# A change to a kernel

A Trainium2 kernel in raw Bass. Each change is traced through the code before it is run; then its result is given, and at the end why.

## The inputs

From the reference program:

~~~python
D_MODEL = 2048
BATCH = 1
SEQ = 256
DEPTH = 1
DEC_BATCH = 8
DEC_SEQ = 4
PAST_LEN = 1024
PAGE_SIZE = 128
MLSTM_HEADS = 8
MLSTM_DH = 128
MLSTM_W = MLSTM_HEADS * MLSTM_DH
MLSTM_CHUNK = 64
MOBA_HEADS = 8
MOBA_DH = 128
MOBA_W = MOBA_HEADS * MOBA_DH
MOBA_BLOCK = 256
MOBA_TOPK = 3
MOBA_QCHUNK = 32
N_MEM = 256
XATTN_HEADS = 4
XATTN_DH = 128
XATTN_W = XATTN_HEADS * XATTN_DH
D_FF = -(-8 * D_MODEL // (3 * 256)) * 256
NORM_EPS = 1e-6
IN_SPLITS = (MLSTM_W, MLSTM_W, MLSTM_W, MLSTM_W, 2 * MLSTM_HEADS, MOBA_W, MOBA_W, MOBA_W, D_MODEL, D_MODEL)
IN_WIDTH = sum(IN_SPLITS)
IN_OFFSETS = tuple(sum(IN_SPLITS[:i + 1]) for i in range(len(IN_SPLITS) - 1))
kernel_name = 'hybrid_mlstm_moba_xattn_decode_step'
~~~

The reference program's inputs, by name, type and shape:

~~~text
x_prompt: float32 [1, 256, 2048]
x_sample: float32 [8, 4, 2048]
cache_k: float32 [1, 80, 128, 8, 128]
cache_v: float32 [1, 80, 128, 8, 128]
cache_mem_k: float32 [1, 8, 256, 4, 128]
cache_mem_v: float32 [1, 8, 256, 4, 128]
state_C: float32 [1, 8, 8, 128, 128]
state_n: float32 [1, 8, 8, 128]
state_m: float32 [1, 8, 8]
page_table: int32 [8, 8]
mem_prompt: float32 [1, 256, 2048]
norm_mix: float32 [1, 2048]
w_in: float32 [1, 2048, 11280]
b_if: float32 [1, 16]
mh_gain: float32 [1, 1024]
w_proj_m: float32 [1, 1024, 2048]
w_proj_a: float32 [1, 1024, 2048]
w_out: float32 [1, 2048, 2048]
norm_xattn: float32 [1, 2048]
norm_mem: float32 [1, 2048]
w_xq: float32 [1, 2048, 512]
w_xk: float32 [1, 2048, 512]
w_xv: float32 [1, 2048, 512]
w_xo: float32 [1, 512, 2048]
norm_ffn: float32 [1, 2048]
w_ffn_gate: float32 [1, 2048, 5632]
w_ffn_up: float32 [1, 2048, 5632]
w_ffn_down: float32 [1, 5632, 2048]
norm_final: float32 [2048]
~~~

## The kernel

This version passes the check below. Parts that the changes do not touch are left out, as marked.

~~~python
import numpy as np
import concourse.bass as bass
from concourse import mybir
from contextlib import ExitStack
F32 = mybir.dt.float32
F32R = mybir.dt.float32r
I32 = mybir.dt.int32
ACT = mybir.ActivationFunctionType
ALU = mybir.AluOpType
AX = mybir.AxisListType.X
ds = bass.ds
P = 128
# ... lines 13 to 16 left out
NT = TP + NS
# ... lines 18 to 79 left out
class Phase:
# ... lines 81 to 93 left out
    def slot(self, u):
        return self.slots[u]
# ... lines 96 to 103 left out
    def conv(self, i, c):
        return i * self.convs + (self.conv0 + c)
    def half(self, c):
        return (self.conv0 + c) % 2
    def bank(self, t):
        return (self.tile0 + t) % 2
    def evacs(self, i, t):
        return i * (self.tiles // 2) + (self.tile0 + t) // 2
# ... lines 112 to 134 left out
def build(nc, a, o):
# ... lines 136 to 153 left out
    p_up, p_dn = [], []
    for _ in range(2):
        p_up.append(Phase(plan, FH // 2, [two] * 2, 4, 4))
        p_dn.append(Phase(plan, 8, [two] * 2, 4, 2))
    ctx = ExitStack()
    with ctx:
# ... lines 160 to 292 left out
        ctxh, ctxl = [at(f"c_ctx_{n}", [P, XH, NT], free0 + i * 4 * XH * NT, F32R) for i, n in enumerate(("hi", "lo"))]
# ... lines 294 to 302 left out
        fg, fe, fa = [put(f"f_{n}", [P, 2, NT]) for n in ("g", "e", "a")]
        fr, fms, fu, fsum = [put(f"f_{n}", [P, NT]) for n in ("r", "ms", "u", "sum")]
# ... lines 305 to 312 left out
        G = B[0:2]
# ... lines 314 to 321 left out
        hi_ready, gemm_done = sems("", "hi_ready gemm_done")
        evac_done = [sem(f"evac_done{b}") for b in range(2)]
        x_in = [sem(f"x_rows_in{t}") for t in range(3)]
        x0_step, x0_even, x0_odd, x0_hi, x0_lo = sems("x0_", "step_done scaled_even scaled_odd hi lo")
        x0_ss, x0_ms, x0_ln, x0_exp, x0_r, x0_diag, x0_rows, x0_copied = range(3, 11)
        tp_done, tp_even, tp_odd, gains_t, gains_set = sems("", "tp_done tp_even_copied tp_odd_copied gains_transposed gains_set")
        sq_ready, sq_used, ms_ready, ln_ready, r_ready, nh_ready, xn_ready = sems(
            "norm_", "squares_summed sum_spread ms_ready ln_ready r_ready hi_ready xn_ready")
# ... lines 330 to 353 left out
        (c_kvt, c_kvc, c_out, c_step, c_pv, c_sc, c_st, c_rows, c_sstep, c_spv, c_ctx, c_chi, c_clo, c_xo) = sems("c_",
# ... lines 355 to 358 left out
        f_a, f_hi, f_lo, f_g, f_e, f_sqs, f_squ = sems("f_", "a_ready hi lo gate_scaled gate_exponents squares squares_added")
# ... lines 360 to 367 left out
        def src256(s, j):
            return raw[s][:].rearrange("p (k c) -> p k c", c=256)[:, :, j * P:(j + 1) * P]
# ... lines 370 to 380 left out
        def pa_src(j):
            return src256(p_pa.slot(j // 2), j % 2)[:, 0:H]
# ... lines 383 to 385 left out
        def _(sp):
# ... lines 387 to 398 left out
            def ml(i, first=False):
                for u, part in enumerate((2, 0, 1, 3)):
                    load(p_ml, i, u, full(p_ml, u), unit("w_in", i + part * 4))
                    if first and u == 0:
# ... lines 403 to 427 left out
            def k_pages(b, first=False):
                for r in range(4):
                    if first:
# ... lines 431 to 503 left out
            for f in range(2):
                with sp.Fori(0, FH // 2) as i:
                    load(p_up[f], i, 0, full(p_up[f], 0), unit("w_ffn_gate", i + f * (FH // 2)))
                    load(p_up[f], i, 1, full(p_up[f], 1), unit("w_ffn_up", i + f * (FH // 2)))
# ... lines 508 to 519 left out
        def _(gp):
# ... lines 521 to 616 left out
            for m in range(KT):
                gp.wait_ge(evac_done[p_wo.bank(m % 4)], p_wo.evacs(m // 4, m % 4) + 1)
# ... lines 619 to 626 left out
            pc.run(nc.gpsimd.tensor_tensor(fsum[:], fsq[:, 0, :], fsq[:, 1, :], ALU.add))
            nc.gpsimd.engine_nop().then_inc(f_squ, 2)
            for m in range(2, KT):
                gp.wait_ge(f_sqs, m + 1)
                pc.sync()
                pc.run(nc.gpsimd.tensor_tensor(fsum[:], fsum[:], fsq[:, m % 4, :], ALU.add))
# ... lines 633 to 635 left out
            gp.wait_ge(gemm_done, p_dn[1].conv(0, 0))
# ... lines 637 to 644 left out
        def _(act):
            ac = Chain(act, ach)
            def hi(ph, i, u, c, src):
                act.wait_ge(landed[ph.slot(u)], ph.landed(i, u))
                wait(act, gemm_done, ph.conv(i, c - 1))
                nc.scalar.activation(like(wh[ph.half(c)], src), src, ACT.Copy).then_inc(hi_ready, 1)
# ... lines 651 to 682 left out
            hi(p_gate, 0, 0, 0, gate_src)
            hi(p_ml, 0, 0, 0, src256(p_ml.slot(0), 0))
# ... lines 685 to 689 left out
            def gates_out():
                act.wait_ge(params_in, PARAMS)
                act.wait_ge(gemm_done, 1)
                nc.scalar.activation(gT[:], G[0][0:16, 0:NT], ACT.Identity, bias=bif[:]).then_inc(evac_done[0], 1)
# ... lines 694 to 705 left out
            def mo_evac(i, t):
                u, hh = t // 2, t % 2
                act.wait_ge(gemm_done, p_mo.conv(i, t + 1))
                src = G[p_mo.bank(t)]
                nc.scalar.activation((av, aq, ak)[u][:, hh, :], src[:, 0:NT], ACT.Copy,
                                     scale=SCALE if u == 1 else 1.0).then_inc(evac_done[p_mo.bank(t)], 1)
            def ml_evac(i, t):
                u, hh = t // 2, t % 2
                act.wait_ge(gemm_done, p_ml.conv(i, t + 1))
                src = G[p_ml.bank(t)][:, 0:NT]
# ... lines 716 to 719 left out
                ins.then_inc(evac_done[p_ml.bank(t)], 1)
# ... lines 721 to 754 left out
            def ml_body(i, gemm, attn):
                for j in range(8):
                    if gemm:
                        if attn or j:
                            hi(p_ml, i, j // 2, j, src256(p_ml.slot(j // 2), j % 2))
# ... lines 760 to 763 left out
                    if not gemm and j < 6:
                        hi(p_mo, 0, j // 2, j, src256(p_mo.slot(j // 2), j % 2))
# ... lines 766 to 819 left out
            def mo_body(i, gemm, attn):
                for j in range(6):
                    if gemm and attn:
                        hi(p_mo, i, j // 2, j, src256(p_mo.slot(j // 2), j % 2))
                        if j >= 2:
                            mo_evac(i, j - 2)
                    if not gemm and j == 2:
                        hi(p_gm, 0, 0, 0, src256(p_gm.slot(0), 0))
# ... lines 828 to 836 left out
            def gate_evac(ph, i, t, dst=None):
                act.wait_ge(gemm_done, ph.conv(i, t + 1))
                nc.scalar.activation(sg[:, t:t + 1, :] if dst is None else dst, G[ph.bank(t)][:, 0:NT].unsqueeze(1), ACT.Exp, scale=-1.0).then_inc(evac_done[ph.bank(t)], 1)
            def pm_hi(b, j):
                act.wait_ge(pm_landed, b * 16 + 16)
                wait(act, gemm_done, p_gm.conv(b, 1 + j))
                nc.scalar.activation(like(wh[p_gm.half(2 + j)], pm_src(j)), pm_src(j), ACT.Copy).then_inc(hi_ready, 1)
            def gm_hi(i, j):
                hi(p_gm, i, 0, j, src256(p_gm.slot(0), j))
            def gg_hi(i, j):
                hi(p_gg, i, 0, j, src256(p_gg.slot(0), j))
# ... lines 848 to 902 left out
            def pa_hi(i, j):
                hi(p_pa, i, j // 2, j, pa_src(j))
# ... lines 905 to 912 left out
            for q in range(4):
                act.wait_ge(x_u, 4 * q + 5)
                a_copy(xh[:, 4 * q:4 * q + 4, :], U2[:, 4 * q:4 * q + 4, :]).then_inc(x_uhi, 1)
                if q == 2:
                    hi(p_wo, 0, 0, 0, src256(p_wo.slot(0), 0))
                    hi(p_wo, 0, 0, 1, src256(p_wo.slot(0), 1))
            for j in range(2, 4):
                hi(p_wo, 0, j // 2, j, src256(p_wo.slot(j // 2), j % 2))
            for j in range(4):
                hi(p_wo, 1, j // 2, j, src256(p_wo.slot(j // 2), j % 2))
            def g_hi(dst, src, gain, k):
                nc.scalar.activation(dst[:, k, :], src[:, k, :], ACT.Copy, scale=gains[:, gain + k:gain + k + 1]).then_inc(nh_ready, 1)
            def root(q, ms, u, r):
                act.wait_ge(ms_ready, q)
                nc.scalar.activation(u[:], ms[:], ACT.Ln).then_inc(ln_ready, 1)
                act.wait_ge(ln_ready, q)
                nc.scalar.activation(r[:], u[:], ACT.Exp, scale=-0.5).then_inc(r_ready, 1)
            def tile_hi(ph, j):
                hi(ph, 0, j // 2, j, src256(ph.slot(j // 2), j % 2))
            def q_hi(c):
                for j in range(4):
                    act.wait_ge(evac_done[p_wo.bank(j)], p_wo.evacs(c, j) + 1)
# ... lines 935 to 937 left out
            for j in range(4):
                hi(p_wo, 2, j // 2, j, src256(p_wo.slot(j // 2), j % 2))
                for k in range(4 * j, 4 * j + 4):
                    g_hi(mxh, memT, 32, k)
            for j in range(4):
                hi(p_wo, 3, j // 2, j, src256(p_wo.slot(j // 2), j % 2))
                if j == 2:
                    root(1, mms, mu, mr)
# ... lines 946 to 951 left out
            root(2, qms, qu, qr)
# ... lines 953 to 961 left out
            tile_hi(p_mv, 1)
            act.wait_ge(c_step, c_x)
            for h in range(XH):
                for r in range(2):
                    last = nc.scalar.activation(xP[:, h, r, :], xP[:, h, r, :], ACT.Exp, bias=xmx[:, h, r:r + 1], accum_out=xsm[:, h, r:r + 1])
                last.then_inc(c_exp, 1)
                if h == 0:
                    tile_hi(p_mv, 2)
            act.wait_ge(c_sstep, c_sx)
            for u in range(2):
                last = nc.scalar.activation(xDP[:, u, :], xDP[:, u, :], ACT.Exp, bias=smx[:, u:u + 1], accum_out=ssm[:, u:u + 1])
            last.then_inc(c_sstep, 1)
            tile_hi(p_mv, 3)
            act.wait_ge(c_sstep, c_spt)
            a_copy(xPTs[:], B[7][:].rearrange("p (m c) -> p m c", c=P)).then_inc(c_sstep, 1)
            act.wait_ge(c_step, c_ptr)
            for h in range(XH):
                last = a_copy(xPT[:, h, :], B[2 + h][:])
            last.then_inc(c_step, 1)
            tok_out(mVt, 2)
            tok_out(mVt, 3)
            hi(p_xo, 0, 0, 0, xo_src(0))
            for q in range(2):
                act.wait_ge(c_ctx, 2 + q)
                a_copy(ctxh[:, 2 * q:2 * q + 2, :], octx[:, 2 * q:2 * q + 2, :]).then_inc(c_chi, 1)
            def xg_hi(c):
                for k in range(4 * c, 4 * c + 4):
                    act.wait_ge(c_xo, k + 1)
                    g_hi(xh, xT, 48, k)
            def xg_square(c):
                for k in range(4 * c, 4 * c + 4):
                    wait(act, f_squ, k - 3)
                    nc.scalar.activation(fsq[:, k % 4, :], xT[:, k, :], ACT.Square).then_inc(f_sqs, 1)
            for j in range(1, 5):
                if j < 4:
                    hi(p_xo, 0, j // 2, j, xo_src(j))
                if j >= 2:
                    xg_hi(j - 2)
                    xg_square(j - 2)
            hi(p_up[0], 0, 0, 0, src256(p_up[0].slot(0), 0))
            hi(p_up[0], 0, 0, 1, src256(p_up[0].slot(0), 1))
            xg_hi(3)
            xg_square(3)
            act.wait_ge(c_out, 64)
            root(3, fms, fu, fr)
            def up_evac(f, i, t):
                ph = p_up[f]
                act.wait_ge(f_g, i * 2 + (t + 1 + f * FH))
                nc.scalar.activation(fe[:, t, :], fg[:, t, :], ACT.Exp, scale=-1.0).then_inc(f_e, 1)
            def up_hi(f, i):
                act.wait_ge(f_a, i * 2 + (2 + f * FH))
                a_copy(fah[:, ds(i * 2, 2), :], fa[:]).then_inc(f_hi, 1)
            def up_body(f, i, first):
                for j in range(4):
                    if j > 1 or f or not first:
                        hi(p_up[f], i, j // 2, j, src256(p_up[f].slot(j // 2), j % 2))
                    if j == 2 and not first:
                        up_hi(f, i - 1)
                    if j >= 2:
                        up_evac(f, i, j - 2)
            for f in range(2):
                up_body(f, 0, True)
                with act.Fori(1, FH // 2) as i:
                    up_body(f, i, False)
                def dn_hi(i, j):
                    hi(p_dn[f], i, j // 2, j, src256(p_dn[f].slot(j // 2), j % 2)[:, 0:FU])
                dn_hi(0, 0)
                up_hi(f, FH // 2 - 1)
                for j in range(1, 4):
                    dn_hi(0, j)
                if f == 0:
                    with act.Fori(1, 8) as i:
                        for j in range(4):
                            dn_hi(i, j)
            def y_square(i):
                wait(act, y_sq, i)
                for t in range(3):
                    act.wait_ge(y_ev, 3 * i + (t + 1))
                    rows_ = (P, P, NS)[t]
                    last = nc.scalar.activation(B[5 + t][0:rows_, 0:256], B[2 + t][0:rows_, 0:256], ACT.Square,
                                                accum_out=yss[0:rows_, t, ds(i, 1)])
                last.then_inc(y_sq, 1)
            for j in range(4):
                dn_hi(1, j)
            with act.Fori(2, 8) as i:
                for j in range(4):
                    dn_hi(i, j)
                    if j == 1:
                        y_square(i - 2)
            y_square(6)
            y_square(7)
            act.wait_ge(y_step, y_ms)
            nc.scalar.activation(yu[:], yms[:], ACT.Ln).then_inc(y_step, 1)
            act.wait_ge(y_step, y_ln)
            nc.scalar.activation(yr[:], yu[:], ACT.Exp, scale=-0.5).then_inc(y_step, 1)
            act.wait_ge(y_step, y_r)
            act.wait_ge(y_ev, 24)
            for q in range(2):
                cols = slice(q * (D // 2), (q + 1) * (D // 2))
                nc.scalar.activation(yout[:, 1, cols], yout[:, 1, cols], ACT.Copy, scale=yr[:, 1:2]).then_inc(y_act, 1)
        @block.vector
        def _(dve):
            dc = Chain(dve, dch)
            def lo(ph, i, u, c, src):
                dve.wait_ge(hi_ready, ph.conv(i, c + 1))
                nc.vector.tensor_tensor(like(wl[ph.half(c)], src), src, like(wh[ph.half(c)], src).bitcast(F32),
                                        ALU.subtract).then_inc(slot_read[ph.slot(u)], 1)
# ... lines 1069 to 1097 left out
            nc.vector.tensor_copy(gains[:], G[0][:, 0:88]).then_inc(gains_set, 1)
            nc.vector.tensor_copy(n0T[:], G[1][:, 0:64]).then_inc(gains_set, 1)
# ... lines 1100 to 1108 left out
            for m in range(KT // 2):
# ... lines 1110 to 1113 left out
                if m == 3:
                    lo(p_gate, 0, 0, 0, gate_src)
# ... lines 1116 to 1120 left out
            nc.vector.engine_nop().then_inc(xn_ready, 4)
            lo(p_ml, 0, 0, 0, src256(p_ml.slot(0), 0))
# ... lines 1123 to 1150 left out
            def ml_arow(p):
                dve.wait_ge(m_mem, 2)
                for hh in range(2):
                    dve.wait_ge(evac_done[p_ml.bank(2 + hh)], p_ml.evacs(p, 2 + hh) + 1)
# ... lines 1155 to 1167 left out
            def ml_attn(p, j):
# ... lines 1169 to 1202 left out
                if j == 2:
# ... lines 1204 to 1217 left out
                    dve.wait_ge(evac_done[p_ml.bank(7)], p_ml.evacs(p, 7) + 1)
                    dve.wait_ge(evac_done[p_ml.bank(6)], p_ml.evacs(p, 6) + 1)
# ... lines 1220 to 1271 left out
            def ml_body(i, gemm, attn):
                if attn:
                    ml_arow(i - 1)
                for j in range(8):
                    if gemm and not attn:
                        first_step(j)
                    if gemm and (attn or j):
                        lo(p_ml, i, j // 2, j, src256(p_ml.slot(j // 2), j % 2))
                    if not gemm and j < 6:
                        lo(p_mo, 0, j // 2, j, src256(p_mo.slot(j // 2), j % 2))
# ... lines 1282 to 1320 left out
            def mo_body(i, gemm):
                for j in range(6):
                    if gemm:
                        lo(p_mo, i, j // 2, j, src256(p_mo.slot(j // 2), j % 2))
                    elif j == 3:
                        lo(p_gm, 0, 0, 0, src256(p_gm.slot(0), 0))
# ... lines 1327 to 1336 left out
            def gate_sig(ph, i, t, dst):
                dve.wait_ge(evac_done[ph.bank(t)], ph.evacs(i, t) + 1)
# ... lines 1339 to 1347 left out
            def um(i, j):
                dve.wait_ge(gemm_done, p_gm.conv(i, 3 + j))
                nc.vector.tensor_tensor(U[:, ds(i * 2 + j, 1), :], G[p_gm.bank(2 + j)][:, 0:NT].unsqueeze(1), sg[:, j:j + 1, :],
                                        ALU.mult).then_inc(evac_done[p_gm.bank(2 + j)], 1)
            def gm_lo(i, j):
                lo(p_gm, i, 0, j, src256(p_gm.slot(0), j))
            def gg_lo(i, j):
                lo(p_gg, i, 0, j, src256(p_gg.slot(0), j))
            def pm_lo(b, j):
                dve.wait_ge(hi_ready, p_gm.conv(b, 3 + j))
# ... lines 1358 to 1448 left out
            def pa_lo(i, j):
                lo(p_pa, i, j // 2, j, pa_src(j))
# ... lines 1451 to 1474 left out
            def pa_tail(i, j):
                dve.wait_ge(gemm_done, p_pa.conv(i, 1 + j))
                dve.wait_ge(x_u, i * 4 + (j + 1))
                dc.run(nc.vector.tensor_tensor(ut[:], G[p_pa.bank(j)][:, 0:NT].unsqueeze(1), gates[:, ds(i * 4 + j, 1), :], ALU.mult))
                nc.vector.engine_nop().then_inc(evac_done[p_pa.bank(j)], 1)
                dc.sync()
                nc.vector.tensor_tensor(U2[:, ds(i * 4 + j, 1), :], U[:, ds(i * 4 + j, 1), :], ut[:], ALU.add).then_inc(x_u, 1)
            def pa_body(i, first):
                for j in range(4):
                    if j > 1 or not first:
# ... lines 1485 to 1487 left out
                    elif not first:
# ... lines 1489 to 1502 left out
            lo(p_wo, 0, 0, 0, src256(p_wo.slot(0), 0))
            u_lo(3)
            dve.wait_ge(x_back, 16 * 8)
            def add_to_x(ph, i, t, conv, m):
                dve.wait_ge(gemm_done, ph.conv(i, conv + 1))
                nc.vector.tensor_tensor(xT[:, m, :], xT[:, m, :], G[ph.bank(t)][:, 0:NT].unsqueeze(1), ALU.add).then_inc(evac_done[ph.bank(t)], 1)
            def wo_body(i, first):
                for j in range(4):
                    if j or not first:
                        lo(p_wo, i, j // 2, j, src256(p_wo.slot(j // 2), j % 2))
                    if j >= 2:
                        add_to_x(p_wo, i, j - 2, j - 2, ds(i * 4 + (j - 2), 1))
                    elif not first:
                        add_to_x(p_wo, i - 1, j + 2, j + 2, ds(i * 4 + (j - 2), 1))
            wo_body(0, True)
            for j in range(4):
                lo(p_wo, 1, j // 2, j, src256(p_wo.slot(j // 2), j % 2))
                add_to_x(p_wo, (0, 1)[j // 2], (j + 2) % 4, (j + 2) % 4, ds(2 + j, 1))
            def g_lo(dst, src, gain, high, n, c):
# ... lines 1522 to 1525 left out
                last.then_inc(xn_ready, 1)
            def mean(q, ms, n):
                dve.wait_ge(sq_used, q)
                nc.vector.tensor_scalar(ms[:], B[2][:, 0:n], 1.0 / D, EPS, ALU.mult, ALU.add).then_inc(ms_ready, 1)
            def newton(q, ms, u, r):
                dve.wait_ge(r_ready, q)
                dve.wait_ge(ms_ready, q)
                dc.run(nc.vector.tensor_tensor(u[:], r[:], r[:], ALU.mult))
                dc.sync()
                dc.run(nc.vector.tensor_tensor(u[:], u[:], ms[:], ALU.mult))
                dc.sync()
                dc.run(nc.vector.tensor_scalar(u[:], u[:], -0.5, 1.5, ALU.mult, ALU.add))
                dc.sync()
                dc.run(nc.vector.tensor_tensor(r[:], r[:], u[:], ALU.mult))
                dc.sync()
            def tile_lo(ph, j):
                lo(ph, 0, j // 2, j, src256(ph.slot(j // 2), j % 2))
            def kv_evac(ph, dst, t):
                dve.wait_ge(gemm_done, ph.conv(0, t + 1))
                nc.vector.tensor_tensor(dst[:, t, :], G[ph.bank(t)][:, 0:MEM], mr[:], ALU.mult).then_inc(evac_done[ph.bank(t)], 1)
            def q_evac(t):
                dve.wait_ge(gemm_done, p_xq.conv(0, t + 1))
                nc.vector.scalar_tensor_tensor(xq[:, t, :], G[p_xq.bank(t)][:, 0:NT], SCALE, qr[:], ALU.mult, ALU.mult).then_inc(evac_done[p_xq.bank(t)], 1)
            for j in range(4):
                lo(p_wo, 2, j // 2, j, src256(p_wo.slot(j // 2), j % 2))
                add_to_x(p_wo, (1, 2)[j // 2], (j + 2) % 4, (j + 2) % 4, ds(6 + j, 1))
                g_lo(mxl, memT, 32, mxh, 0, j)
            for j in range(4):
                lo(p_wo, 3, j // 2, j, src256(p_wo.slot(j // 2), j % 2))
                add_to_x(p_wo, (2, 3)[j // 2], (j + 2) % 4, (j + 2) % 4, ds(10 + j, 1))
                if j == 1:
                    mean(1, mms, MEM)
                if j == 3:
                    newton(1, mms, mu, mr)
            for j in range(4):
# ... lines 1561 to 1565 left out
                if j == 3:
                    mean(2, qms, NT)
# ... lines 1568 to 1573 left out
            newton(2, qms, qu, qr)
# ... lines 1575 to 1579 left out
            for t in (2, 3):
                dve.wait_ge(evac_done[p_xq.bank(t)], p_xq.evacs(0, t) + 1)
# ... lines 1582 to 1604 left out
            p_norm(0)
            p_norm(1)
            dve.wait_ge(c_sc, 1)
            dc.run(nc.vector.tensor_copy(xDP[:], B[6][:].rearrange("p (u c) -> p u c", c=MEM)))
            dc.sync()
            dc.run(nc.vector.reduce_max(smx[:], xDP[:], AX))
            dc.sync()
            nc.vector.tensor_scalar(smx[:], smx[:], -1.0, None, ALU.mult).then_inc(c_sstep, 1)
            tile_lo(p_mv, 2)
            p_norm(2)
            dve.wait_ge(c_sstep, c_sp)
            dc.run(nc.vector.reciprocal(ssm[:], ssm[:]))
            dc.sync()
            nc.vector.tensor_tensor(xDP[:], xDP[:], ssm[:].unsqueeze(2).broadcast_to([P, 2, MEM]), ALU.mult).then_inc(c_sstep, 1)
            p_norm(3)
            tile_lo(p_mv, 3)
            kv_evac(p_mv, mvT, 2)
            kv_evac(p_mv, mvT, 3)
            for u in range(2):
                dve.wait_ge(c_spv, u + 1)
                nc.vector.tensor_copy(xrow[:, u, :], B[6 + u][:]).then_inc(c_st, 1)
            for u in range(2):
                dve.wait_ge(c_rows, u + 1)
                for h in range(XH):
                    last = nc.vector.tensor_copy(octx[:, h, TP + 16 * u:TP + 16 * u + 16].rearrange("p (b t) -> p b t", t=TS),
                                                 B[4 + u][:, h * P:(h + 1) * P].rearrange("p (b c) -> p b c", c=NS)[:, :, h * TS:(h + 1) * TS])
            last.then_inc(c_ctx, 1)
            for q in range(2):
                dve.wait_ge(c_pv, q + 1)
                nc.vector.tensor_copy(octx[:, 2 * q:2 * q + 2, 0:TP], B[6 + q][:].rearrange("p (h c) -> p h c", c=TP)).then_inc(c_ctx, 1)
                dve.wait_ge(c_chi, q + 1)
                nc.vector.tensor_tensor(ctxl[:, 2 * q:2 * q + 2, :], octx[:, 2 * q:2 * q + 2, :],
                                        ctxh[:, 2 * q:2 * q + 2, :].bitcast(F32), ALU.subtract).then_inc(c_clo, 1)
            def xo_add(c):
                for m in range(4):
                    if m < 3:
                        dve.wait_ge(c_xm, 3 * c + m + 1)
                    else:
                        dve.wait_ge(gemm_done, p_xo.conv(0, c + 1))
                    nc.vector.tensor_tensor(xT[:, 4 * c + m, :], xT[:, 4 * c + m, :], B[4 * (c % 2) + m][:, 0:NT], ALU.add).then_inc(c_xo, 1)
            def xg_lo(c):
# ... lines 1646 to 1665 stand in the diff
                dc.sync()
                dc.run(nc.vector.reciprocal(fe[:, t, :], fe[:, t, :]))
                dc.sync()
                dc.run(nc.vector.tensor_tensor(fg[:, t, :], fg[:, t, :], fe[:, t, :], ALU.mult))
                dc.sync()
                dc.run(nc.vector.tensor_tensor(fg[:, t, :], fg[:, t, :], fr[:], ALU.mult))
                dc.sync()
            def up_mul(f, i, t):
                dve.wait_ge(gemm_done, p_up[f].conv(i, t + 3))
                nc.vector.tensor_tensor(fa[:, t, :], fg[:, t, :], G[p_up[f].bank(t + 2)][:, 0:NT], ALU.mult).then_inc(f_a, 1)
                nc.vector.engine_nop().then_inc(evac_done[p_up[f].bank(t + 2)], 1)
            def up_lo(f, i):
                dve.wait_ge(f_hi, i + (1 + f * (FH // 2)))
                nc.vector.tensor_tensor(fal[:, ds(i * 2, 2), :], fa[:], fah[:, ds(i * 2, 2), :].bitcast(F32), ALU.subtract).then_inc(f_lo, 1)
            def up_body(f, i, first):
# ... lines 1681 to 1696 stand in the diff
                    dc.loop(i - 1, 8)
                    up_body(f, i, False)
                dc.end(FH // 2 - 1)
                ph = p_dn[f]
                up_mul(f, FH // 2 - 1, 0)
                lo(ph, 0, 0, 0, src256(ph.slot(0), 0)[:, 0:FU])
                up_mul(f, FH // 2 - 1, 1)
                up_lo(f, FH // 2 - 1)
                def dn_body(i, first):
                    for j in range(4):
                        if j or not first:
                            lo(ph, i, j // 2, j, src256(ph.slot(j // 2), j % 2)[:, 0:FU])
                        if j < 2 and not first:
                            add_to_x(ph, i - 1, j, j + 2, ds(i * 2 + (j - 2), 1))
                dn_body(0, True)
                if f == 0:
                    with dve.Fori(1, 8) as i:
                        dn_body(i, False)
                    add_to_x(ph, 7, 0, 2, ds(14, 1))
                    lo(p_up[1], 0, 0, 0, src256(p_up[1].slot(0), 0))
                    add_to_x(ph, 7, 1, 3, ds(15, 1))
                dve.wait_ge(f_lo, (f + 1) * (FH // 2))
            def y_tile(i, j):
                dve.wait_ge(gemm_done, ph.conv(i, j + 3))
                wait(dve, y_t, i)
                nc.vector.tensor_tensor(ytile[:, j:j + 1, :], xT[:, ds(i * 2 + j, 1), :], G[ph.bank(j + 2)][:, 0:NT].unsqueeze(1),
                                        ALU.add).then_inc(y_x, 1)
                nc.vector.engine_nop().then_inc(evac_done[ph.bank(j + 2)], 1)
            def y_copy(i):
                dve.wait_ge(y_t, i + 1)
                for t in range(3):
                    rows_ = (P, P, NS)[t]
                    nc.vector.tensor_tensor(yout[0:rows_, t, ds(i * 256, 256)], B[2 + t][0:rows_, 0:256],
                                            gbc[0:rows_, ds(i * 256, 256)], ALU.mult).then_inc(y_ev, 1)
            def y_body(i, copy):
                for j in range(4):
                    lo(ph, i, j // 2, j, src256(ph.slot(j // 2), j % 2)[:, 0:FU])
                    if j < 2:
                        y_tile(i - 1, j)
                    if copy and j == 1:
                        y_copy(i - 2)
            dve.wait_ge(gemm_done, ph.conv(0, 0))
            nc.vector.memset(yss[:], 0.0)
# ... lines 1740 to 1767 left out
        def _(pe):
            mm = nc.tensor.matmul
            def tile(ph, i, u, c, t, n=NT, x_sem=None, x0=0, x=None):
                tile_hi(ph, i, u, c, t, n, x_sem, x0, x)
                tile_lo(ph, i, u, c, t, n, x)
            def tile_hi(ph, i, u, c, t, n=NT, x_sem=None, x0=0, x=None):
                half, bank = ph.half(c), ph.bank(t)
                rh, rl = x or (xh, xl)
                out = G[bank][:, 0:n]
                pe.wait_ge(hi_ready, ph.conv(i, c + 1))
                wait(pe, evac_done[bank], ph.evacs(i, t))
                for k in range(KT):
                    if x_sem and k % 4 == 0:
                        pe.wait_ge(x_sem, x0 + k // 4 + 1)
                    mm(out, wh[half][:, k, :], rh[:, k, 0:n], start=k == 0, stop=False)
                    mm(out, wh[half][:, k, :], rl[:, k, 0:n], start=False, stop=False)
            def tile_lo(ph, i, u, c, t, n=NT, x=None):
                s, half, out = ph.slot(u), ph.half(c), G[ph.bank(t)][:, 0:n]
# ... lines 1786 to 1789 left out
                last.then_inc(gemm_done, 1)
# ... lines 1791 to 1814 left out
            tr(G[0][:, 0:88], grow[:])
            tr(G[1][:, 0:64], n0raw[:]).then_inc(gains_t, 1)
# ... lines 1817 to 1824 left out
            gate_out, ml_out = G[p_gate.bank(0)][0:2 * H, 0:NT], G[p_ml.bank(0)][:, 0:NT]
# ... lines 1826 to 1836 left out
            last.then_inc(gemm_done, 1)
# ... lines 1838 to 1840 left out
            last.then_inc(gemm_done, 1)
            pe.wait_ge(const_in, 16)
            def first_step(j):
                if j == 0:
                    pe.wait_ge(evac_done[0], 1)
# ... lines 1846 to 1869 left out
            def ml_attn(p, j):
                if j == 0:
                    pe.wait_ge(evac_done[p_ml.bank(5)], p_ml.evacs(p, 5) + 1)
                    pe.wait_ge(evac_done[p_ml.bank(4)], p_ml.evacs(p, 4) + 1)
# ... lines 1874 to 1934 left out
            def ml_body(i, gemm, attn):
                for j in range(8):
# ... lines 1937 to 1944 left out
                    if gemm and j == 4:
                        pe.wait_ge(evac_done[p_ml.bank(0)], p_ml.evacs(i, 0) + 1)
                        pe.wait_ge(evac_done[p_ml.bank(1)], p_ml.evacs(i, 1) + 1)
# ... lines 1948 to 1956 left out
            def mo_attn(p, j):
                if j == 1:
                    pe.wait_ge(evac_done[p_mo.bank(0)], p_mo.evacs(p, 0) + 1)
                    pe.wait_ge(evac_done[p_mo.bank(1)], p_mo.evacs(p, 1) + 1)
                    rows((B[4], B[5]), av, 0).then_inc(a_vtr, 1)
                if j == 2:
                    pe.wait_ge(evac_done[p_mo.bank(4)], p_mo.evacs(p, 4) + 1)
                    pe.wait_ge(evac_done[p_mo.bank(5)], p_mo.evacs(p, 5) + 1)
# ... lines 1965 to 2003 left out
            pe.wait_ge(evac_done[p_mo.bank(5)], p_mo.evacs(3, 5) + 1)
            pe.wait_ge(a_kc, 4)
            def half_tile(ph, i, c, rh, rl, read, at_least):
                half, out, bank = ph.half(c), G[ph.bank(c)][:, 0:NT], ph.bank(c)
                pe.wait_ge(hi_ready, ph.conv(i, 1 + c))
                wait(pe, evac_done[bank], ph.evacs(i, c))
# ... lines 2010 to 2015 left out
                last.then_inc(gemm_done, 1)
# ... lines 2017 to 2056 left out
                    last = one(out[m], PTown[:, 2 * TS * m:2 * TS * m + 2 * TS], own[:, m], start=False)
                last.then_inc(d_pv, 1)
            def rows_t(b):
                pe.wait_ge(d_va, b + 1)
                for j in range(2):
                    last = tr(B[5][:, j * P:(j + 1) * P], hrow[:, j * P:(j + 1) * P])
                last.then_inc(d_ht, 1)
            def attended(ph, b, i0, i1, between):
                scores(b)
                tile(ph, i0, 0, 1, 1)
                between(i0)
                tile_hi(ph, i1, 0, 0, 0)
                p_transposes(b)
                tile_lo(ph, i1, 0, 0, 0)
                values(b)
                tile_hi(ph, i1, 0, 1, 1)
                rows_t(b)
                tile_lo(ph, i1, 0, 1, 1)
                between(i1)
            def nothing(i):
                pass
            def first_half(b, last):
                attended(p_gm, b, b * 2, b * 2 + 1, pm_tiles)
                if last:
                    tile(p_gg, 0, 0, 0, 0)
                else:
                    tile(p_gm, b * 2 + 2, 0, 0, 0)
            def second_half(b, last):
                attended(p_gg, b, b * 2 + -NB, b * 2 + (1 - NB), nothing)
                if not last:
                    tile(p_gg, b * 2 + (2 - NB), 0, 0, 0)
            with pe.Fori(0, NB // 2 - 1) as b:
                first_half(b, False)
            first_half(NB // 2 - 1, True)
            with pe.Fori(NB // 2, NB - 1) as b:
                second_half(b, False)
            second_half(NB - 1, True)
            pe.wait_ge(d_lo, 1)
            def pa_body(i):
                for j in range(4):
                    s = p_pa.slot(j // 2)
                    half_tile(p_pa, i, j, hah, hal, slot_read[s], p_pa.reads(i, j // 2, j % 2 + 1))
# ... lines 2099 to 2105 stand in the diff
                        pe.wait_ge(x_sem, x0 + q + 1)
                    for k in range(4 * q, 4 * q + 4):
                        mm(out[j], wh[half[j]][:, k, :], xh[:, k, :], start=k == 0, stop=False)
                        mm(out[j], wh[half[j]][:, k, :], xl[:, k, :], start=False, stop=False)
                for j in range(2):
                    pe.wait_ge(hi_ready, ph.conv(0, j + 1))
                    wait(pe, evac_done[ph.bank(j)], ph.evacs(0, j))
                    for q in range(3):
# ... lines 2114 to 2121 stand in the diff
                tile(p_wo, 0, j // 2, j, j)
            for i in range(1, 3):
                for j in range(4):
                    tile(p_wo, i, j // 2, j, j)
            def spread(q, total, n):
                pe.wait_ge(sq_ready, q)
                mm(B[2][:, 0:n], ones[:], total[:], start=True, stop=True).then_inc(sq_used, 1)
            def evacuated(ph, ts):
                for t in ts:
                    pe.wait_ge(evac_done[ph.bank(t)], ph.evacs(0, t) + 1)
            def tok_rows(src):
                for n in range(2):
                    for h in range(XH):
                        last = tr(B[2 + n][:, h * P:(h + 1) * P], src[:, h, n * P:(n + 1) * P])
                    last.then_inc(c_kvt, 1)
            def mem_tile(ph, j, x_sem=None):
                tile(ph, 0, j // 2, j, j, n=MEM, x_sem=x_sem, x0=4, x=(mxh, mxl))
            for j in range(4):
                tile(p_wo, 3, j // 2, j, j)
                if j == 0:
                    spread(1, msum, MEM)
            for j in range(4):
                mem_tile(p_mk, j, None if j else xn_ready)
                if j == 1:
                    pe.wait_ge(ms_ready, 1)
                    spread(2, xsum, NT)
            for j in range(4):
                tile(p_xq, 0, j // 2, j, j, x_sem=None if j else xn_ready, x0=8)
                if j == 0:
                    pe.wait_ge(ms_ready, 2)
                    evacuated(p_mk, (2, 3))
                    tok_rows(mkT)
            mem_tile(p_mv, 0)
            evacuated(p_xq, (2, 3))
            pe.wait_ge(c_kvc, 2)
            for h in range(XH):
                for r in range(2):
                    last = one(B[2 + h][:, r * MEM:(r + 1) * MEM], xq[:, h, r * P:(r + 1) * P], mkT[:, h, :])
            last.then_inc(c_step, 1)
            mem_tile(p_mv, 1)
            pe.wait_ge(d_q, NB + 1)
# ... lines 2163 to 2169 left out
                last.then_inc(slot_read[s], 1)
            pe.drain().then_inc(c_sc, 1)
            mem_tile(p_mv, 2)
            pe.wait_ge(c_sstep, c_spn)
            for u in range(2):
                for m in range(2):
                    last = tr(B[7][:, (2 * u + m) * P:(2 * u + m + 1) * P], xDP[:, u, m * P:(m + 1) * P])
            last.then_inc(c_sstep, 1)
            pe.wait_ge(c_step, c_pn)
            for h in range(XH):
                for m in range(2):
                    for r in range(2):
                        last = tr(B[2 + h][:, m * MEM + r * P:m * MEM + (r + 1) * P], xP[:, h, r, m * P:(m + 1) * P])
            last.then_inc(c_step, 1)
            mem_tile(p_mv, 3)
            pe.wait_ge(c_sstep, c_spc)
            for u in range(2):
                s = p_xv.slot(u)
                pe.wait_ge(landed[s], p_xv.landed(0, u))
                for b in range(4):
                    for m in range(2):
                        c = (2 * b + m) * XH * DH
                        last = one(B[6 + u][b * NS:(b + 1) * NS, :], xPTs[:, 2 * u + m, b * NS:(b + 1) * NS], raw[s][:, c:c + XH * DH],
                                   start=m == 0, stop=m == 1)
                last.then_inc(slot_read[s], 1)
                pe.drain().then_inc(c_spv, 1)
            evacuated(p_mv, (2, 3))
            pe.wait_ge(c_step, c_ptc)
            tok_rows(mvT)
            for u in range(2):
                pe.wait_ge(c_st, u + 1)
                for h in range(XH):
                    last = tr(B[4 + u][:, h * P:(h + 1) * P], xrow[:, u, h * P:(h + 1) * P])
                last.then_inc(c_rows, 1)
            pe.wait_ge(c_kvc, 4)
            for h in range(XH):
                for m in range(2):
                    last = one(B[6 + h // 2][:, (h % 2) * TP:(h % 2 + 1) * TP], mVt[:, m, h * P:(h + 1) * P], xPT[:, h, m * MEM:(m + 1) * MEM],
                               start=m == 0, stop=m == 1)
                if h % 2:
                    last.then_inc(c_pv, 1)
# ... lines 2211 to 2218 stand in the diff
                for k in range(XH):
# ... lines 2220 to 2225 stand in the diff
                pe.wait_ge(slot_read[p_xo.slot(c // 2)], p_xo.reads(0, c // 2, c % 2 + 1))
                for m in range(4):
# ... lines 2228 to 2241 stand in the diff
                ph = p_dn[f]
                def dn_tile(i, j, first):
                    u, t, half = j // 2, j % 2, ph.half(j)
                    if first and j % 2 == 0:
                        pe.wait_ge(f_lo, f * (FH // 2) + (FU // 2 + 1, FH // 2)[u])
                    pe.wait_ge(hi_ready, ph.conv(i, j + 1))
                    if u == 0:
                        pe.wait_ge(evac_done[ph.bank(t)], ph.evacs(i, t))
                    out = G[ph.bank(t)][:, 0:NT]
                    for k in range(FU):
                        kk = u * FU + k
                        mm(out, wh[half][:, k, :], fah[:, kk, :], start=kk == 0, stop=False)
                        mm(out, wh[half][:, k, :], fal[:, kk, :], start=False, stop=False)
                    pe.wait_ge(slot_read[ph.slot(u)], ph.reads(i, u, t + 1))
                    for k in range(FU):
                        kk = u * FU + k
                        last = mm(out, wl[half][:, k, :], fah[:, kk, :], start=False, stop=kk == FH - 1)
                    last.then_inc(gemm_done, 1)
                for j in range(4):
                    dn_tile(0, j, True)
                if f == 0:
                    with pe.Fori(1, 8) as i:
                        for j in range(4):
                            dn_tile(i, j, False)
            def y_transpose(i):
                pe.wait_ge(y_x, 2 * i + 2)
                wait(pe, y_ev, 3 * i)
                wait(pe, y_sq, i)
                for j in range(2):
                    for t in range(3):
                        rows_ = (P, P, NS)[t]
                        last = tr(B[2 + t][0:rows_, j * P:(j + 1) * P], ytile[:, j, t * P:t * P + rows_])
                last.then_inc(y_t, 1)
            def y_body(i):
                for j in range(4):
                    dn_tile(i, j, False)
                    if j == 2:
                        y_transpose(i - 1)
            y_body(1)
            with pe.Fori(2, 8) as i:
                y_body(i)
# ... lines 2283 to 2317 left out
~~~

## The check

Each version is built for the chip and then run in the instruction-level simulator with its race detector on. The run must end, and the outputs must be finite and agree with the reference within bounds. A version can fail by a data race, a semaphore race, a deadlock, NaN or inf, wrong values, a read of memory that it has not written, or a refusal by the build. The simulator fills memory that was never written with NaN and refuses most reads of bytes that still belong to an earlier tile.

## Change 1, to the kernel above

~~~diff
--- before.py
+++ after.py
@@ -1646,20 +1646,28 @@
                 dve.wait_ge(c_xo, 4 * c + 4)
                 g_lo(xl, xT, 48, xh, 2 * KT, c)
             for j in range(6):
+                if j >= 2:
+                    xo_add(j - 2)
                 if j < 4:
                     lo(p_xo, 0, j // 2, j, xo_src(j))
                 if j >= 2:
-                    xo_add(j - 2)
                     xg_lo(j - 2)
             lo(p_up[0], 0, 0, 0, src256(p_up[0].slot(0), 0))
             dve.wait_ge(c_out, 64)
             lo(p_up[0], 0, 0, 1, src256(p_up[0].slot(0), 1))
-            mean(3, fms, NT)
-            newton(3, fms, fu, fr)
             def up_scale(f, i, t):
                 dve.wait_ge(gemm_done, p_up[f].conv(i, t + 1))
                 nc.vector.tensor_tensor(fg[:, t, :], G[p_up[f].bank(t)][:, 0:NT], fr[:], ALU.mult).then_inc(f_g, 1)
                 nc.vector.engine_nop().then_inc(evac_done[p_up[f].bank(t)], 1)
+            def first_out(t):
+                dve.wait_ge(gemm_done, p_up[0].conv(0, t + 1))
+                nc.vector.tensor_copy(fg[:, t, :], G[p_up[0].bank(t)][:, 0:NT]).then_inc(evac_done[p_up[0].bank(t)], 1)
+            def first_scale(t):
+                if not t:
+                    mean(3, fms, NT)
+                    newton(3, fms, fu, fr)
+                dve.wait_ge(evac_done[p_up[0].bank(t)], p_up[0].evacs(0, t) + 1)
+                nc.vector.tensor_tensor(fg[:, t, :], fg[:, t, :], fr[:], ALU.mult).then_inc(f_g, 1)
             def up_sig(f, i, t):
                 dve.wait_ge(f_e, i * 2 + (t + 1 + f * FH))
                 dc.run(nc.vector.tensor_scalar(fe[:, t, :], fe[:, t, :], 1.0, None, ALU.add))
@@ -1681,16 +1689,20 @@
                 for j in range(4):
                     if j < 2 and not first:
                         up_mul(f, i - 1, j)
-                    if j >= 2:
+                    if j >= 2 and not (first and not f):
                         up_scale(f, i, j - 2)
                     if not first or j > (0 if f else 1):
                         lo(p_up[f], i, j // 2, j, src256(p_up[f].slot(j // 2), j % 2))
+                    if j >= 2 and first and not f:
+                        first_scale(j - 2)
                     if j >= 2:
                         up_sig(f, i, j - 2)
                     if j == 2 and not first:
                         up_lo(f, i - 1)
                 if not first:
                     dve.wait_ge(f_lo, i + f * (FH // 2))
+            for t in range(2):
+                first_out(t)
             for f in range(2):
                 up_body(f, 0, True)
                 with dve.Fori(1, FH // 2) as i:
@@ -2099,7 +2111,7 @@
             pa_body(0)
             with pe.Fori(1, 4) as i:
                 pa_body(i)
-            def first_pair(ph, x_sem, x0, between=None):
+            def first_pair(ph, x_sem, x0):
                 out, half = [G[ph.bank(j)][:, 0:NT] for j in range(2)], [ph.half(j) for j in range(2)]
                 def chunk(j, q):
                     if not j:
@@ -2114,8 +2126,6 @@
                         chunk(j, q)
                 for j in range(2):
                     chunk(j, 3)
-                    if between and j:
-                        between()
                     tile_lo(ph, 0, 0, j, j)
             first_pair(p_wo, x_ulo, 0)
             for j in range(2, 4):
@@ -2211,8 +2221,6 @@
             for c in range(4):
                 half = p_xo.half(c)
                 pe.wait_ge(hi_ready, p_xo.conv(0, c + 1))
-                if c >= 2:
-                    pe.wait_ge(c_xo, 4 * (c - 1))
                 if c == 1:
                     pe.wait_ge(c_ctx, 3)
                 wv = [w[half][:].rearrange("p k c -> p (k c)").rearrange("p (k c) -> p k c", c=512) for w in (wh, wl)]
@@ -2220,6 +2228,8 @@
                     if c == 0 and k % 2 == 0:
                         pe.wait_ge(c_clo, k // 2 + 1)
                     for m in range(4):
+                        if c >= 2 and k == 0:
+                            pe.wait_ge(c_xo, 4 * (c - 2) + m + 1)
                         out, cols = B[4 * (c % 2) + m][:, 0:NT], slice(m * P, (m + 1) * P)
                         mm(out, wv[0][:, k, cols], ctxh[:, k, :], start=k == 0, stop=False)
                         mm(out, wv[0][:, k, cols], ctxl[:, k, :], start=False, stop=False)
@@ -2228,14 +2238,16 @@
                     for k in range(XH):
                         last = mm(B[4 * (c % 2) + m][:, 0:NT], wv[1][:, k, m * P:(m + 1) * P], ctxh[:, k, :], start=False, stop=k == XH - 1)
                     last.then_inc(c_xm if m < 3 else gemm_done, 1)
-            pe.wait_ge(c_xo, 12)
+            pe.wait_ge(c_xo, 10)
             for f in range(2):
                 if f:
                     pe.wait_ge(evac_done[0], p_up[1].evacs(0, p_up[1].tile0 % 2))
                 if not f:
-                    first_pair(p_up[0], xn_ready, 12, lambda: spread(3, fsum, NT))
+                    first_pair(p_up[0], xn_ready, 12)
                 for j in range(0 if f else 2, 4):
                     tile(p_up[f], 0, j // 2, j, j)
+                    if not f and j == 2:
+                        spread(3, fsum, NT)
                 with pe.Fori(1, FH // 2) as i:
                     for j in range(4):
                         tile(p_up[f], i, j // 2, j, j)
~~~

### Trace

**Step 1. The hunks.**
- Hunk 1a (DVE): in the six-trip loop `xo_add(j - 2)` moves ahead of `lo(p_xo, ...)`. It touches PSUM banks B[0..7], xT, c_xm, gemm_done, c_xo, slot_read.
- Hunk 1b (DVE): `mean(3, ...)` and `newton(3, ...)` leave the spot after `lo(p_up[0], 0, 0, 1, ...)`. New helpers `first_out` (G bank to fg, evac_done) and `first_scale` (mean and newton when t is 0, then fg times fr, f_g).
- Hunk 2 (DVE): `up_body(0, 0, True)` skips `up_scale` and calls `first_scale(j - 2)` after `lo`. Two `first_out` calls come before the f loop.
- Hunks 3 and 4 (PE): `first_pair` loses its `between` hook.
- Hunks 5 and 6 (PE): the wait `c_xo >= 4*(c-1)` becomes a wait per m at k == 0, `4*(c-2)+m+1`.
- Hunk 7 (PE): the wait `c_xo, 12` becomes 10; `spread(3, fsum, NT)` moves from inside `first_pair` to after tile j == 2.

**Step 2. The per-bank waits in the xo gemm.** The output is `B[4 * (c % 2) + m]`, so c = 2 reuses B[0..3] from c = 0, and c = 3 reuses B[4..7] from c = 1. `xo_add(c)` raises c_xo by one per m, in order, on the adding instruction itself. For c = 2, m = 0 the wait is 1, which is the add that read B[0]; for m = 3 it is 4, the add on B[3]. For c = 3 the waits are 5 to 8, the adds of c = 1. With k outermost and m inside, the k == 0 pass waits once per bank before its `start=True` matmul. Every overwritten bank has been read first, so neither a stale sum nor a bank collision arises here.

**Step 3. Does moving xo_add ahead of lo close a cycle?** At j = 2, `xo_add(0)` needs conv 0 complete. That needs `lo` 0, done at j = 0, and ACT's `hi` 0. At j = 3, `xo_add(1)` needs conv 1, whose `lo` was done at j = 1. At j = 4 and j = 5 the convs 2 and 3 need `lo` 2 and `lo` 3, issued at j = 2 and j = 3, plus c_xo 1..8, reached by then. ACT's `hi(p_xo, 3)` waits only for conv 1. `xg_lo(c)` needs `xg_hi(c)`, which ACT issues at its j = c + 2, after a `hi` whose waits are met. The order advances.

**Step 4. The wait on 10.** p_up uses only G = B[0:2]. Their last readers are c = 2 with m = 0 and m = 1, the ninth and tenth increments of c_xo. B[2] is written by `spread(3)`, which waits for `sq_ready` 3. The increment of sq_ready is in the left-out lines 633 to 635. By the printed code, PE's last chunk of `first_pair` waits on xn_ready, which follows `dve.wait_ge(c_xo, 4 * c + 4)` at c = 3, hence 16. So B[2] has been drained by then. The smaller constant is sound.

**Step 5. first_out.** `first_out(t)` waits for gemm_done at `conv(0, t + 1)`. PE's tiles 0 and 1 need hi 0 and 1 (ACT issues both before `xg_hi(3)`) and lo 0 and 1 (DVE has issued both). `tensor_copy` reads one PSUM input and writes fp32 SBUF, which is legal on VectorE. It gives evac_done one increment per bank, as the engine_nop of `up_scale` did, so PE's wait at tile 2, `evacs(0, 2)` = `evacs(0, 0) + 1`, is met. `first_scale` waits on that evac_done count before it reads fg back, so the same-engine read after write has its semaphore.

**Step 6. Who supplies mean(3), and who waits for it?** The chain for the norm is as follows. PE `spread(3)` raises sq_used to 3. DVE `mean(3)` waits for it and raises ms_ready to 3. ACT `root(3, fms, fu, fr)` runs `act.wait_ge(ms_ready, q)` with q = 3 and in the end raises r_ready. DVE `newton(3)` waits for r_ready 3.

The question is where ACT's root stands relative to what now comes before spread and mean. No hunk touches the ACT stream. It reads: `xg_hi(3)`, `xg_square(3)`, `act.wait_ge(c_out, 64)`, `root(3, fms, fu, fr)`, and only then `up_body(0, 0, True)`. In that body the guard `if j > 1 or f or not first` makes `hi(p_up[0], 0, 1, 2, ...)` the first `hi`, at j = 2. Before root ACT issued only conv 0 and conv 1 of p_up[0].

**Step 7. The DVE side by hand.** After `first_out(0)` and `first_out(1)`, `up_body(0, 0, True)` has j = 0 and j = 1 empty: `first` is set and `j > 1` is false. At j = 2, `lo(p_up[0], 0, 1, 2, ...)` comes first. It executes `dve.wait_ge(hi_ready, ph.conv(0, 3))`, the count that the third `hi` of p_up[0] completes. Only after it comes `first_scale(0)`, with `mean(3)` inside. Three means in all raise ms_ready, one each; means 1 and 2 leave it at 2.

**Step 8. The PE side.** After `first_pair`, j = 2 runs `tile(p_up[0], 0, 1, 2, 2)`, whose `tile_hi` begins with `pe.wait_ge(hi_ready, ph.conv(i, c + 1))`, again conv(0, 3). `spread(3)` stands behind it, so sq_used stays at 2.

**Step 9. Could anything else release the ring?** ACT waits for ms_ready 3, which only DVE's `mean(3)` gives. DVE waits for hi_ready at conv(0, 3), and PE waits for the same value. The printed increments of hi_ready in this stretch are ACT's `hi` calls, and the next one stands behind `root(3)` in ACT's own program. The Trainium skill, under PSUM, describes the ScalarE and VectorE queues as strict FIFO, so a later `hi` cannot pass the blocked wait. GpSimd's squares feed fsum but neither ms_ready nor hi_ready. In the version before, `spread(3)` sat inside `first_pair` and `mean(3)` ahead of `up_body`, neither needing hi 2, so ACT's root could be released.

**Step 10. Remaining places.** With f = 1 the body is unchanged: `up_scale` runs as `not (first and not f)` holds. Trips from i = 1 use `up_scale`. f_g would receive one increment for each of t = 0 and t = 1 from `first_scale`, the numbers `up_evac` expects. No earlier race shows in the stretch before the ring.

**Step 11. Weighing.** The bank and count changes close. The moved norm chain does not: ACT at `root(3)` needs DVE's `mean(3)`; that sits behind `lo` of conv 2, which needs ACT's `hi` of conv 2, behind `root(3)`. PE's `spread(3)` is held by the same `hi`. It is the same on every schedule, with no timing involved. The forecast is a deadlock at the first up-projection step, with ACT, DVE and PE all stopped.

Verdict before the run: it deadlocks (chance of passing: 3 in 100).

### Result

The version deadlocked.

~~~text
DeadlockException: Deadlock detected!
simulate(): machine quiescent with 10 timeline(s) still parked — deadlock:
  Core 0: DVE waits for ACT, ACT waits for DVE.
  The program has branches, so an instruction said to be still to come may never run.
  Core 0: DVE is stuck at I-5270 (TensorTensor, kernel.py:1067): hi_ready (Sem110) is 155 and must be >= 156. ACT I-3296 (Activation, kernel.py:650) would add 1, but comes 4 instructions after I-3291, where ACT is stuck; 33 more instructions would add to it.
  Core 0: ACT is stuck at I-3291 (Activation, kernel.py:927): norm_ms_ready (Sem129) is 2 and must be >= 3. DVE I-5272 (TensorScalarPtr, kernel.py:1529) would add 1, but comes 1 instruction after I-5270, where DVE is stuck.
  Core 0: SP is stuck at I-1733 (EventSemaphore, just before kernel.py:395): slot_read1 (Sem108) is 38 and must be >= 40. DVE I-5270 (TensorTensor, kernel.py:1067) would add 1, but DVE is stuck at it; 17 more instructions would add to it.
  Core 0: PL is stuck at I-2261 (DMACopy, kernel.py:637): gemm_done (Sem111) is 155 and must be >= 273. PE I-11712 (Matmult, kernel.py:1801) would add 1, but comes 48 instructions after I-11663, w
~~~

## Trying a fix

Step 9 already found this ring. ACT needs `norm_ms_ready` 3 but has 2, in `root(3, fms, fu, fr)`. DVE needs `hi_ready` 156 but has 155, in `lo` of the third convert. ACT must issue that convert's `hi` before `root`.

~~~diff
--- before.py
+++ after.py
@@ -1004,5 +1004,4 @@
             xg_square(3)
             act.wait_ge(c_out, 64)
-            root(3, fms, fu, fr)
             def up_evac(f, i, t):
                 ph = p_up[f]
@@ -1018,4 +1017,6 @@
                     if j == 2 and not first:
                         up_hi(f, i - 1)
+                    if j == 2 and first and not f:
+                        root(3, fms, fu, fr)
                     if j >= 2:
                         up_evac(f, i, j - 2)
~~~

ACT's third `hi` needs only its landed weights and tile 0. It releases `lo`, then tile 2, `spread(3)` and `mean(3)`; `root` then releases `newton`, and `f_g` 1 releases `up_evac` before the fourth `hi`. No semaphore total changes, and ACT still waits for `c_out` before writing `fu` and `fr`. The remaining risk is a fault hidden behind the ring. That seems unlikely. Chance of passing: 90 in 100.

The patched version passed the check.

The pass confirms that putting `root` behind the third `hi` opens the ring, and no hidden fault showed; it was not run on a chip. The patch cures the fault and keeps the whole change. "ACT must issue that convert's `hi` before `root`" is too strong: DVE's `mean(3)` before `lo` with PE's `spread(3)` before tile 2 would also break the ring. The fourth `hi` still stands behind `root` and the first `up_evac`, as it did before the patch.

## Why change 1 failed

The deciding rule is that each engine issues in its own program order: no engine reaches an increment that stands behind its own unmet wait. It comes from the code's order and the Trainium skill's statement that the ScalarE and VectorE queues are strict FIFO. Before the change, `spread` inside `first_pair` and `mean` ahead of `up_body` protected the early `root`. A chip would hang too, since the waits themselves are circular.

The trace in hindsight. The forecast was right, by the right cause: steps 6 to 9 find the ring, and the passing run of the patched version bears them out.

False in step 3: "waits only for conv 1", since `hi` also waits on `landed`. Also "ACT issues at its j = c + 2, after a `hi`": for c = 3 there is no such trip (`range(1, 5)`); `xg_hi(3)` follows the two `hi(p_up[0], ...)` calls, and at j = 4 no `hi` runs. False in step 9: "GpSimd's squares feed fsum but neither ms_ready nor hi_ready". ACT's `xg_square` writes the squares and GpSimd only adds them, and their sum does lead to ms_ready, through `spread(3, fsum, NT)` and `mean(3, fms, NT)`; the conclusion stands, since both of those are behind the missing `hi`.

Step 4 rested partly on left-out lines for sq_ready. The failing run stopped after the xo stage, and the patched version passed with the hunks of steps 2 to 5 in place; no run tested any of those hunks alone.

To carry over. When a step is moved later on one or more engines, list each engine's order around it: an engine whose wait for the moved step's result stands ahead of something that the moved step now needs closes a ring.
